# A change to a kernel

A Trainium2 kernel in raw Bass. Each change is traced through the code before it is run; then its result is given, and at the end why.

## The inputs

From the reference program:

~~~python
D_MODEL = 1024
BATCH = 1
SEQ = 128
DEPTH = 2
DEC_BATCH = 1
DEC_SEQ = 256
PAST_LEN = 128
GRID_W = 64
MIX_W = D_MODEL
NA_HEADS = 8
NA_HD = MIX_W // 2 // NA_HEADS
NA_W = NA_HEADS * NA_HD
NA_KH = 8
NA_KW = 16
NA_QCB = 16
NA_KCB = 32
CTX_QBLK = 128
GDN_HEADS = 4
GDN_DK = MIX_W // 2 // GDN_HEADS
GDN_DV = GDN_DK
GDN_W = GDN_HEADS * GDN_DV
CONV_K = 5
GDN_CHUNK = 64
ROPE_BASE = 10000.0
N_GROUPS = 4
EXP_PER_GROUP = 4
N_EXPERTS = N_GROUPS * EXP_PER_GROUP
TOP_K = 2
EXPERT_FF = D_MODEL // 2
EPS = 1e-6
N_IN = 3 * NA_W + 4 * GDN_W + 4 * GDN_HEADS
SPLITS = (NA_W, 2 * NA_W, 3 * NA_W, 3 * NA_W + 3 * GDN_W, 3 * NA_W + 4 * GDN_W, 3 * NA_W + 4 * GDN_W + 2 * GDN_HEADS)
kernel_name = "hybrid_na_gdn_hmoe_diffusion_step"
F32 = jnp.float32
~~~

The reference program's inputs, by name, type and shape:

~~~text
x_prompt: float32 [1, 128, 1024]
x_sample: float32 [1, 256, 1024]
c: float32 [1, 1024]
cache_k: float32 [1, 2, 128, 8, 64]
cache_v: float32 [1, 2, 128, 8, 64]
state_ssm: float32 [1, 2, 2, 4, 128, 128]
c_ctx: float32 [1024]
ada_w: float32 [2, 1024, 6144]
ada_b: float32 [2, 6144]
norm1_g: float32 [2, 1024]
norm2_g: float32 [2, 1024]
w_in: float32 [2, 1024, 3600]
w_out: float32 [2, 1024, 1024]
na_qn_g: float32 [2, 64]
na_kn_g: float32 [2, 64]
na_rpb: float32 [2, 8, 15, 31]
gdn_conv_w: float32 [2, 5, 1536]
gdn_a_log: float32 [2, 2, 4]
gdn_dt_bias: float32 [2, 2, 4]
gdn_norm_g: float32 [2, 128]
moe_w_rg: float32 [2, 1024, 4]
moe_b_rg: float32 [2, 4]
moe_w_re: float32 [2, 1024, 16]
moe_b_re: float32 [2, 16]
moe_w1: float32 [2, 16, 1024, 512]
moe_w3: float32 [2, 16, 1024, 512]
moe_w2: float32 [2, 16, 512, 1024]
~~~

## The kernel

This version passes the check below. Parts that the changes do not touch are left out, as marked.

~~~python
from contextlib import ExitStack
import concourse.bass as bass
import numpy as np
from concourse import mybir
ALU = mybir.AluOpType
ACT = mybir.ActivationFunctionType
F32 = mybir.dt.float32
BF16 = mybir.dt.bfloat16
I32 = mybir.dt.int32
U32 = mybir.dt.uint32
AX = mybir.AxisListType.X
P = 128
D = 1024
KC = D // P
CTX, LAT, PAST = 128, 256, 128
TOK = CTX + LAT
TILES = TOK // P
STREAM = [0, 1, 1]
DEPTH = 2
HEADS, HD = 8, 64
GRID_W, ROWS, NA_KW = 64, LAT // 64, 16
RPB_H, RPB_W = 15, 31
GH, GD = 4, 128
# ... lines 24 to 26 left out
EXPERTS, GROUPS, PER = 16, 4, 4
EPS = 1e-6
BIG = 1.0e30
SLAB = 4096
N_ADA, N_WIN, N_OUT = 12, 7, 2
EARLY = 4
PRE_SLOTS = 5
WIN_ORDER = [6, 3, 4, 5, 0, 1, 2]
WIN_SLOTS = [4, 1, 0, 3, 4, 3, 4]
LATE_SLOTS = [3, 4]
MOE_SLOTS = [0, 1, 2, 5, 3, 4]
# ... lines 38 to 43 stand in the diff
RULE_AT = 4
SHARE = 4
BLOCK = 32
BLOCKS = P // BLOCK
MATS = TILES * GH
N_FIRST, N_SMALL = DEPTH + 2, 2 * DEPTH + 5
# ... lines 50 to 52 left out
def constants():
# ... lines 54 to 62 left out
    half = GD // 2
# ... lines 64 to 82 left out
    at, where, cols = 0, {}, []
# ... lines 84 to 89 left out
def pre_slabs():
    out = []
    for l in range(DEPTH):
# ... lines 93 to 95 left out
        first = [("ada", 0, i) for i in range(EARLY)] if l == 0 else []
        out.append(first + [("win", l, j) for j in WIN_ORDER] + ada + [("wout", l, j) for j in range(N_OUT)])
    return out
def mixing_plan(slabs):
    products, rows_at, cols_at = [[[] for _ in range(POINTS)] for _ in range(3)]
    first, last = 2, POINTS - 3
# ... lines 102 to 112 left out
def expert_plan():
    last = {r: max(s for s in range(UNITS) if r in quad_experts(s)) for r in range(QUAD)}
# ... lines 115 to 121 left out
    for what, n in phases:
# ... lines 123 to 131 left out
    for i, slab in enumerate(needed):
# ... lines 133 to 135 left out
        else:
            old, phase = given_back[i - 6]
# ... lines 138 to 145 left out
    def __call__(self, sem, more=1):
# ... lines 147 to 160 left out
def program(nc, x_prompt, x_sample, c, cache_k, cache_v, state_ssm, c_ctx, ada_w, ada_b, norm1_g,
            norm2_g, w_in, w_out, na_qn_g, na_kn_g, na_rpb, gdn_conv_w, gdn_a_log, gdn_dt_bias,
            gdn_norm_g, moe_w_rg, moe_b_rg, moe_w_re, moe_b_re, moe_w1, moe_w3, moe_w2, tables,
            y_prompt, y_sample, new_k, new_v, new_state, where, CAP=CAPACITY):
    OVER = (TOK + CAP - 1) // CAP - 1
    ctx = ExitStack()
    with ctx:
        def sb(name, shape, dt=F32):
            return ctx.enter_context(nc.sbuf_tensor(name, shape, dt))
        def sem(name):
            return ctx.enter_context(nc.semaphore(name))
        bank = [ctx.enter_context(nc.psum_tensor(f"bank{i}", [P, 512], F32)) for i in range(8)]
# ... lines 173 to 175 left out
        expert_dram = nc.dram_tensor("expert_dram", [(1 + OVER) * EXPERTS * CAP, D], F32, kind="Internal").ap()
        const = sb("const", list(tables.shape))
        ring = sb("ring", [P, PRE_SLOTS, SLAB])
        x = sb("x", [P, TILES, D])
        hT = sb("hT", [P, KC, TOK])
# ... lines 181 to 194 left out
        idx_row = sb("idx_row", [P, TILES, 2], U32)
        most = sb("most", [1, 1], I32)
        tokid_b = sb("tokid_b", [P, TILES, 2], BF16)
        arena = sb("arena", [P, ARENA])
        def tab(name):
            at, shape = where[name]
            size = int(np.prod(shape))
            flat = const[:, at:at + size]
            if len(shape) == 1:
                return flat
            names = "abcd"[:len(shape)]
            return flat.rearrange(f"p ({' '.join(names)}) -> p {' '.join(names)}",
                                  **{k: int(v) for k, v in zip(names, shape)})
        at_now = [0]
        def take(n, reset=None):
            if reset is not None:
                at_now[0] = reset
            at_now[0] += n
            assert at_now[0] <= ARENA, at_now[0]
            return arena[:, at_now[0] - n:at_now[0]]
        ident, one_col = tab("ident"), tab("one")
        ones = one_col.broadcast_to([P, P])
        rows = take(3 * P, 0).rearrange("p (r n) -> p r n", r=3)
        gq = take(3 * 1536, 0).rearrange("p (t s h d) -> p t s h d", t=TILES, s=3, h=GH)
        zg = take(3 * 512).rearrange("p (t n) -> p t n", t=TILES)
        z = take(3 * 512, 6144).rearrange("p (t n) -> p t n", t=TILES)
        pT = z.rearrange("p t n -> p (t n)").rearrange("p (b n) -> p b n", b=2)
        v_sb = take(3 * 512).rearrange("p (t n) -> p t n", t=TILES)
        v_past = take(512)
        qT = take(4 * TOK).rearrange("p (h n) -> p h n", h=4)
# ... lines 225 to 231 stand in the diff
        turn_a = take(256, 16128).rearrange("p (h n) -> p h n", h=2)
        junk_c = take(768, 15360).rearrange("p (b t n) -> p b t n", b=2, t=TILES)
        CW = 2 + CTX + 2 + 2 + LAT + 2
        CO = CW - 4
        conv_in = take(2 * CW, 9728).rearrange("p (b n) -> p b n", b=2)
        conv_acc = take(2 * CO).rearrange("p (b n) -> p b n", b=2)
        decay_m = take(1024, 18432).rearrange("p (b h n) -> p b h n", b=2, h=GH)
        weighed = take(2 * MATS * P, 16384).rearrange("p (d m n) -> p d m n", d=2, m=MATS)
        k_past = take(512, 14848)
        bias = [take(4 * BIAS_ROWS * GRID_W, at).rearrange("p (h r n) -> p h r n", h=4, r=BIAS_ROWS) for at in (19456, 13312)]
        junk_g = k_past.rearrange("p (h n) -> p h n", h=GH)
        gate1 = [take(1024, 9728), take(1024, 12288)]
        work = ring[:, 0:3, :].rearrange("p s n -> p (s n)")
# ... lines 245 to 250 left out
        turn_b = work[:, 12032:12288].rearrange("p (h n) -> p h n", h=2)
        def by_head(a):
            return a.rearrange("p (b h n) -> p b h n", b=2, h=GH)
        rest = by_head(work[:, 3072:4096])
# ... lines 255 to 260 stand in the diff
        silu_a = take(1024).rearrange("p (b n) -> p b n", b=2)
        h_e = take(1024).rearrange("p (b n) -> p b n", b=2)
        hT_e = take(1024).rearrange("p (b k n) -> p b k n", b=2, k=4)
        y_e = take(2048).rearrange("p (b n) -> p b n", b=2)
        diag2 = take(TILES * P, at_now[0] - 2048).rearrange("p (t n) -> p t n", t=TILES)
# ... lines 266 to 277 stand in the diff
            assert at_small[0] <= N_SCRAP
            return small[:, at_small[0] - n:at_small[0]]
        def smt(n):
            return sm(TILES * n).rearrange("p (t n) -> p t n", t=TILES)
# ... lines 282 to 286 left out
        ba, beta, decay, ga, gabs, ea = smt(16), smt(8), smt(8), smt(8), smt(8), sm(8)
        qss, qr = smt(8), smt(8)
        neg_max, row_sum = smt(8), smt(8)
        gexp = sm(6 * MATS).rearrange("p (d w m) -> p d w m", d=2, w=3)
        n_exp = sm(2 * MATS).rearrange("p (d m) -> p d m", d=2)
        n_beta = smt(8)
        oss, orr = sm(12).rearrange("p (t n) -> p t n", t=TILES), sm(12).rearrange("p (t n) -> p t n", t=TILES)
# ... lines 294 to 300 stand in the diff
        flags = sm(2 * BATCHES).rearrange("p (s n) -> p s n", s=2)
        flag_now = sm(2)
        consts_in, rows_in, weights_in, x_in = map(sem, ("consts_in", "rows_in", "weights_in", "x_in"))
        gates_in = sem("gates_in")
        dve_step, act_step, pool_step = map(sem, ("dve_step", "act_step", "pool_step"))
# ... lines 306 to 322 left out
        decay_rhs, decay_kept, gsum_ready, gexp_ready = map(sem, ("decay_rhs", "decay_kept", "gsum_ready", "gexp_ready"))
        raw_ready, raw_out, raw_in = sem("raw_ready"), sem("raw_out"), sem("raw_in")
        solved, solved_out, solved_in, zeroed = map(sem, ("solved", "solved_out", "solved_in", "zeroed"))
        raw_out_b, raw_in_b, solved_t_in = sem("raw_out_b"), sem("raw_in_b"), sem("solved_t_in")
        pool_scaled = sem("pool_scaled")
        state_in, state_out = sem("state_in"), sem("state_out")
        osq_ready = sem("osq_ready")
        og_ready = sem("og_ready")
        tok_stored = sem("tok_stored")
# ... lines 332 to 347 stand in the diff
        spare = [expert_sems(f"over{l}") for l in range(DEPTH)]
        spare_in = [[sem(f"over{l}_in{i}") for i in range(6)] for l in range(DEPTH)]
        def slot(s):
            return ring[:, s, :] if s < PRE_SLOTS else slot5
        def wide(s):
            return slot(s).rearrange("p (k n) -> p k n", k=KC)
# ... lines 354 to 365 left out
            for i, name in enumerate(slabs):
                pre_slot[name] = place_of(slabs, i)
                held[pre_slot[name]] += 1
                pre_turn[name] = held[pre_slot[name]]
# ... lines 370 to 376 stand in the diff
                     and held_last[0] % QUAD in quad_experts(p[1] % UNITS)]
# ... lines 378 to 383 stand in the diff
            n = Counts()
            jobs = {"dve": 0, "act": 0, "ada": 0}
            def dve_bank(*name):
                b = jobs["dve"]
                jobs["dve"] += 1
# ... lines 389 to 391 left out
                return bank[b % 3]
            def act_bank(*name):
                b = jobs["act"]
# ... lines 395 to 399 left out
            def mm(out, lhsT, rhs, start=True, stop=True):
                return nc.tensor.matmul(out, lhsT, rhs, start=start, stop=stop)
# ... lines 402 to 414 left out
            def ada_product(slab):
                arrived(pe, *slab)
                at = jobs["ada"] % SHARE
                if at == 0 and jobs["ada"]:
                    pe.wait_ge(ada_taken, jobs["ada"] // SHARE)
                w = wide(pre_slot[slab])
                first = 2 * (SHARE - 1 - at)
# ... lines 422 to 438 left out
            for l in range(DEPTH):
# ... lines 440 to 522 left out
                def decay_sums(j):
                    pe.wait_ge(decay_rhs, n(decay_rhs))
                    b = act_bank("dt", l, j)
                    mm(b[:], tab(("gt", "lt")[j % 2]), flat(decay_m[:, j % 2])).then_inc(for_act, 1)
# ... lines 527 to 607 left out
                def weigh(step):
# ... lines 609 to 613 left out
                    for i in range(0, n_heads, 2):
                        for q, v in enumerate(values):
                            for j in range(2):
                                h = h0 + i + j
                                at = (3 * j + (q if t else i // 2)) * P
# ... lines 619 to 834 left out
                def turn_tokens(s, n, j):
                    for half in range(2):
                        tr4(bank[half], x_e[:, j, half * 512:(half + 1) * 512]).then_inc(s["transposed"], 1)
                def up(b, j, s_, w):
                    for k in range(KC):
                        for u, (r, _) in enumerate(strips(s_)):
                            at = slice(STRIP * u, STRIP * (u + 1))
                            last = mm(b[at, :], xT_e[:, j, k, at], wide(w[r])[:, k, :], k == 0, k == KC - 1)
                    return last
                def down(half, j, s_, w):
                    for k in range(4):
                        for u, (r, _) in enumerate(strips(s_)):
                            at = slice(STRIP * u, STRIP * (u + 1))
# ... lines 848 to 859 left out
                def run_batches(l):
                    first, end = l * BATCHES, (l + 1) * BATCHES
                    def tokens(n):
                        pe.wait_ge(es["gathered"][n % 2], 16 * (n // 2 + 1))
                        turn_tokens(es, n, n % 2)
                    def h_cols(n):
                        pe.wait_ge(es["h"], n + 1)
                        tr4(bank[4], h_e[:, n % 2, :]).then_inc(es["hTp"], 1)
                    def results(n):
                        w = batch_slabs(l, n - first, 2)
                        pe.wait_ge(es["hT"], n + 1)
                        for half in range(2):
                            if n:
                                pe.wait_ge(es["y"], n * 2 + half - 1)
                            down(half, n % 2, (n - first) % UNITS, w).then_inc(es["y_full"], 1)
                    tokens(first)
                    for n in range(first, end):
                        s_ = (n - first) % UNITS
                        if n > first:
                            h_cols(n - 1)
                        w = batch_slabs(l, n - first, 0)
                        pe.wait_ge(es["xT"], n * 2 + 2)
                        up(bank[2], n % 2, s_, w).then_inc(es["a_full"], 1)
                        if n + 1 < end:
                            tokens(n + 1)
                        w = batch_slabs(l, n - first, 1)
# ... lines 886 to 894 stand in the diff
                            n = q * UNITS + (again * BATCHES + s_)
                            r0 = quad_experts(s_)[0]
                            w = [{r: MOE_SLOTS[2 * m + r - r0] for r in quad_experts(s_)} for m in range(3)]
                            pe.wait_ge(s["gathered"][0], n * 16 + 16)
# ... lines 899 to 902 left out
                            up(bank[2], 0, s_, w[0]).then_inc(s["a_full"], 1)
                            up(bank[3], 0, s_, w[1]).then_inc(s["b_full"], 1)
                            pe.wait_ge(s["h"], n + 1)
                            tr4(bank[4], h_e[:, 0, :]).then_inc(s["hTp"], 1)
                            pe.wait_ge(s["hT"], n + 1)
                            for half in range(2):
                                down(half, 0, s_, w[2]).then_inc(s["y_full"], 1)
                            pe.wait_ge(s["y"], n * 2 + 2)
                pe.wait_ge(act_emptied, jobs["act"])
# ... lines 912 to 924 stand in the diff
            sp.dma_start(rows[0:96, 0, :], ada_b.rearrange("l (j p) -> (l j) p", p=P)).then_inc(rows_in, 16)
            sp.dma_start(rows[96:112, 0, :], norm1_g.rearrange("l (k p) -> (l k) p", p=P)).then_inc(rows_in, 16)
            sp.dma_start(rows[112:128, 0, :], norm2_g.rearrange("l (k p) -> (l k) p", p=P)).then_inc(rows_in, 16)
            sp.dma_start(rows[0:120, 1, :], gdn_conv_w.rearrange("l t (f p) -> (l t f) p", p=P)).then_inc(rows_in, 16)
# ... lines 929 to 957 left out
            def store_y(s, n, j, row):
                sp.wait_ge(s["y"], n * 2 + 2)
                dst = expert_dram.rearrange("(b r) n -> r b n", r=P)[:, bass.ds(row, 1)]
                sp.dma_start(dst, y_e[:, j, :].unsqueeze(1)).then_inc(s["y_stored"][j], 16)
            for l in range(DEPTH):
                def bias_rows(half):
                    for row in range(2):
                        for h in range(4):
                            at = ((l * HEADS + 4 * half + h) * RPB_H + 5 - row) * RPB_W + NA_KW - GRID_W
                            src = bass.AP(na_rpb.tensor, at, [[1, GRID_W], [RPB_W, BIAS_ROWS], [1, GRID_W]])
                            sp.dma_start(bias[half][row * GRID_W:(row + 1) * GRID_W, h], src).then_inc(bias_in[half], 16)
                def blocks_out():
                    sp.wait_ge(raw_ready, 3 * (l + 1))
                    for b in range(BLOCKS):
                        at = slice(BLOCK * b, BLOCK * (b + 1))
                        sp.dma_start(raw_dram[0, MATS * b:MATS * (b + 1)].rearrange("m (j i) -> j m i", j=BLOCK),
                                     inv[at, 0, :, at]).then_inc(raw_out, 16)
                    sp.wait_ge(raw_out, 64 * (l + 1))
                    sp.dma_start(sub_v[0:48], raw_dram[0]).then_inc(raw_in, 16)
                def blocks_back():
# ... lines 978 to 983 left out
                    for d in range(2):
                        for b in range(BLOCKS):
                            at = slice(BLOCK * b, BLOCK * (b + 1))
                            src = inv_dram[d, 0, MATS * b:MATS * (b + 1)].rearrange("m (j i) -> j m i", j=BLOCK)
                            sp.dma_start(inv[at, d, :, at], src).then_inc(solved_in, 16)
# ... lines 989 to 994 left out
                    sp.dma_start(wide(pre_slot[name]), src).then_inc(slab_in[pre_slot[name]], 16)
                for i, name in enumerate(PRE[l]):
                    if l and i < len(AHEAD):
# ... lines 998 to 1003 stand in the diff
                        sp.wait_ge(es["y_full"], 2 * BATCHES * l)
                    load_slab(name)
                    if name == ("win", 0, 3):
# ... lines 1007 to 1028 left out
                        slab_done([name for name in PRE[l] if pre_slot[name] == s][-1])
                    load(slab)
                for phase in PHASES:
                    what, n_ = phase
# ... lines 1033 to 1054 stand in the diff
                            for s_ in range(UNITS):
                                n_ = q * UNITS + (again * BATCHES + s_)
                                for m in range(3):
                                    for o, r in enumerate(quad_experts(s_)):
                                        put(2 * m + o, m, q * QUAD + (l * EXPERTS + r), spare_in[l][2 * m + o])
                                store_y(s, n_, 0, q * UNITS + ((again + 1) * BATCHES + s_))
                                sp.wait_ge(s["y_stored"][0], n_ * 16 + 16)
                                sp.sem_inc(s["go"])
                    for _, j in AHEAD:
                        if l + 1 < DEPTH:
                            load_slab(("win", l + 1, j))
            for t in range(TILES):
                sp.wait_ge(x_ready, TILES * (2 * DEPTH - 1) + t + 1)
                dst = y_prompt[0] if t == 0 else y_sample[0, (t - 1) * P:t * P]
                sp.dma_start(dst, x[:, t, :]).then_inc(out_stored, 16)
            sp.wait_ge(out_stored, 16 * TILES)
# ... lines 1071 to 1077 stand in the diff
            def filled(*name):
                act.wait_ge(for_act, job[name])
                return bank[4 + (job[name] - 1) % 3]
            def link(ins):
                ins.then_inc(act_step, 1)
                act.wait_ge(act_step, n(act_step))
            def f(out, in_, func=ACT.Copy, **kw):
                return nc.scalar.activation(out, in_, func, **kw)
# ... lines 1086 to 1089 left out
            def squares(l, which, t, half=None):
# ... lines 1091 to 1093 left out
                if half is None:
                    f(junk1, x[:, t, :], ACT.Square, accum_out=ss[:, t, 0:1]).then_inc(ss_ready, 1)
# ... lines 1096 to 1112 left out
            for l in range(DEPTH):
# ... lines 1114 to 1149 left out
                def conv_back(c):
# ... lines 1151 to 1158 left out
                    f(gq[:, :, c // 4, c % 4, :], b[:, 0:TOK].rearrange("p (t n) -> p t n", t=TILES)).then_inc(act_emptied, 1)
# ... lines 1160 to 1162 left out
                for c in range(12):
# ... lines 1164 to 1167 left out
                    f(conv_in[:, c % 2, CTX + 6:CTX + 6 + LAT], b[:, CTX:TOK]).then_inc(act_emptied, 1)
# ... lines 1169 to 1210 left out
                f(kT[:, :, TOK:512], b[:].rearrange("p (h n) -> p h n", h=4)).then_inc(act_emptied, 1)
                def probs(step):
                    t, h0, n_heads = STEPS[step]
                    for i, (no, heads_) in enumerate(jobs_of(step)):
                        b = filled("score", l, no)
                        act.wait_ge(s_ready, N_SCORES * l + no + 1)
                        for j, h in enumerate(heads_):
                            at, keys = (j * P, CTX) if t == 0 else (0, LAT + PAST)
# ... lines 1219 to 1228 left out
                def attended(t):
                    act.wait_ge(pv_done, N_STEPS * l + [s for s in range(N_STEPS) if STEPS[s][0] == t][-1] + 1)
                    f(hT[:, 0:4, t * P:(t + 1) * P], bank[7][:].rearrange("p (k n) -> p k n", k=4)).then_inc(o_na_ready, 1)
                def mixed_T(name, t, k0):
                    b = filled(name, l, t)
                    f(hT[:, k0:k0 + 4, t * P:(t + 1) * P], b[:].rearrange("p (k n) -> p k n", k=4)).then_inc(act_emptied, 1)
# ... lines 1235 to 1297 left out
                def tokens_T(s, n_, j, once=False):
                    for half in range(2):
# ... lines 1300 to 1302 left out
                        f(xT_e[:, j, 4 * half:4 * half + 4, :],
                          bank[half][:].rearrange("p (k n) -> p k n", k=4)).then_inc(s["xT"], 1)
                def silu(s, n_, j, once=False):
# ... lines 1306 to 1308 left out
                    f(silu_a[:, j, :], bank[2][:], ACT.Silu).then_inc(s["silu"], 1)
                def h_T(s, n_, j):
                    act.wait_ge(s["hTp"], n_ + 1)
                    f(hT_e[:, j, :, :], bank[4][:].rearrange("p (k n) -> p k n", k=4)).then_inc(s["hT"], 1)
                first, end = l * BATCHES, (l + 1) * BATCHES
                tokens_T(es, first, first % 2, first < 2)
                for n_ in range(first, end):
                    if n_ > first:
                        h_T(es, n_ - 1, (n_ - 1) % 2)
# ... lines 1318 to 1323 stand in the diff
                with act.If(top > CAP):
                    for again in range(OVER):
                        with act.Fori(0, EXPERTS // QUAD) as q:
                            for s_ in range(UNITS):
                                n_ = q * UNITS + (again * BATCHES + s_)
# ... lines 1329 to 1332 left out
        def _(dve):
# ... lines 1334 to 1341 left out
            def link(ins):
                ins.then_inc(dve_step, 1)
                dve.wait_ge(dve_step, n(dve_step))
            def tt(out, a, b, op=ALU.mult):
                return vec.tensor_tensor(out, a, b, op)
            def ts(out, a, s1, s2=None, op0=ALU.mult, op1=None):
                if op1 is None:
                    return vec.tensor_scalar(out, a, s1, None, op0)
                return vec.tensor_scalar(out, a, s1, s2, op0, op1)
            def stt(out, a, s, b, op0, op1):
                return vec.scalar_tensor_tensor(out, a, s, b, op0, op1)
# ... lines 1353 to 1364 left out
            def inverse_root(dst, src, scale, done=None):
# ... lines 1366 to 1370 left out
                for step in range(3):
                    link(tt(t, y, y))
                    link(stt(t, t, -0.5, v, ALU.mult, ALU.mult))
                    ins = stt(dst if step == 2 else y, t, 1.5, y, ALU.add, ALU.mult)
                    if step == 2 and done:
                        ins.then_inc(done, 1)
# ... lines 1377 to 1379 left out
            def token_scale(l, which, t):
                dve.wait_ge(ss_ready, 9 * l + (t + 1 if which == 1 else 5 + 2 * t))
                v, y, r = v_now, y_now, t_now
                if which == 1:
                    link(ts(v, ss[:, t, 0:1], D * EPS, op0=ALU.add))
                else:
                    link(stt(v, ss[:, t, 0:1], D * EPS, ss[:, t, 1:2], ALU.add, ALU.add))
                link(ts(y.bitcast(I32), v.bitcast(I32), 1, op0=ALU.logical_shift_right))
                link(ts(y.bitcast(I32), y.bitcast(I32), -1.0, float(0x5f3759df), ALU.mult, ALU.add))
                for three in (-3.0, -12.0, -768.0):
                    link(stt(r, y, y, v, ALU.mult, ALU.mult))
# ... lines 1391 to 1396 stand in the diff
            def ada_row(slab):
                no = slab_job[slab][1]
                dve.wait_ge(ada_full, no)
                vec.tensor_copy(mrow[:, (no // SHARE - 1) % 2, :], bank[3][:]).then_inc(ada_taken, 1)
            def ada_col(slab):
# ... lines 1402 to 1404 left out
                tt(mods[:, layer, 4 * i:4 * i + 4 * SHARE, :].rearrange("p (i q) s -> p i q s", q=4),
                   b[:, 0:8 * SHARE].rearrange("p (q i s) -> p i q s", q=4, s=2),
                   cols[:, 0, 48 * layer + 4 * i:48 * layer + 4 * i + 4 * SHARE].rearrange("p (i q) -> p i q", q=4)
                   .unsqueeze(3).broadcast_to([P, SHARE, 4, 2]), ALU.add).then_inc(dve_emptied, 1)
# ... lines 1409 to 1416 left out
            for l in range(DEPTH):
# ... lines 1418 to 1451 left out
                stt(gabs, ga, -1.0, ga, ALU.mult, ALU.max).then_inc(gates_x, 1)
                link(ts(ga, ga, 0.0, op0=ALU.max))
                def gates():
# ... lines 1455 to 1459 left out
                    ts(n_beta, beta, -1.0).then_inc(gates_ready, 1)
# ... lines 1461 to 1466 left out
                def head_lengths():
                    dve.wait_ge(sq_ready, l + 1)
                    inverse_root(flat(qr), flat(qss), 1.0)
                    ts(qr[:, :, 0:4], qr[:, :, 0:4], GD ** -0.5).then_inc(qr_ready, 1)
# ... lines 1471 to 1480 left out
                def lengths_and_turn(t):
                    qk = gq[:, t, 0:2].rearrange("p s h d -> p (s h) d")
                    ins = tt(qk, qk, over(qr[:, t, :], GD))
                    if t:
# ... lines 1485 to 1493 left out
                        ins = tt(x2, turn[:, 2], turn[:, 0], ALU.add)
                    ins.then_inc(gq_normed, 1)
                for c in range(12):
# ... lines 1497 to 1500 left out
                    for tap in range(CONV):
# ... lines 1502 to 1506 left out
                        else:
                            stt(acc, src[:, tap:tap + CO], w, acc, ALU.mult, ALU.add).then_inc(conv_ready, 1)
# ... lines 1509 to 1525 left out
                def qk_norm(j):
# ... lines 1527 to 1533 left out
                    stt(dst3, dst3, (HD ** -0.5, 1.0)[which], heads(head_g[:, l, which, :], HEADS),
                        ALU.mult, ALU.mult).then_inc(zn_ready, 1)
                def head_products(t):
# ... lines 1537 to 1550 left out
                    ts(n_exp[:, :, GH * t:GH * t + GH], gexp[:, :, 0, GH * t:GH * t + GH], -1.0).then_inc(raw_ready, 1)
# ... lines 1552 to 1596 left out
                def turns(step):
# ... lines 1598 to 1603 left out
                    tt(turn_a, heads(tab("flip") if t else ident, 2), over(sums[:, 0:2], P)).then_inc(turn_ready, 1)
# ... lines 1605 to 1624 left out
                def rule(k):
# ... lines 1626 to 1657 left out
                    elif k == 7:
# ... lines 1659 to 1665 left out
                        for d in range(2):
# ... lines 1667 to 1669 left out
                            tt(acc, acc, b[:], ALU.add).then_inc(dve_emptied, 1)
# ... lines 1671 to 1688 left out
                    elif k == 10:
                        for d in range(2):
# ... lines 1691 to 1693 left out
                            tt(acc, acc, b[:], ALU.add).then_inc(dve_emptied, 1)
# ... lines 1695 to 1712 left out
                dve.wait_ge(act_emptied, job["gate", l, 1, 1, 1])
                def out_half(t, j):
# ... lines 1715 to 1720 left out
                    tt(part, part, silu_a[:, j, :], ALU.add).then_inc(x_ready if j else x_half, 1)
                first_4, first_16 = tab("first")[:, EXPERTS - 4:EXPERTS], tab("first")
                def best_group(t):
                    b = filled("logits", l, t)
                    lg4, oh, top, t3_ = lg[:, t, 0:4], oh_g[:, t, :], m_g[:, t:t + 1], t3[:, t:t + 1]
                    tt(lg[:, t, :], b[:, 0:20], b_rt[:, l, :], ALU.add).then_inc(dve_emptied, 1)
# ... lines 1727 to 1731 left out
                def best_experts(t):
# ... lines 1733 to 1742 left out
                    tt(chosen[:, t, :], choice[:, t, 0, :], choice[:, t, 1, :], ALU.add).then_inc(routed, 1)
# ... lines 1744 to 1764 left out
                stt(place, b[:, 0:48].rearrange("p (t n) -> p t n", t=TILES), 1.0, chosen, ALU.add,
                    ALU.mult).then_inc(dve_emptied, 1)
                dve.wait_ge(dve_emptied, job["place", l])
                def count():
# ... lines 1769 to 1771 left out
                    vec.tensor_copy(most[:], t1[0:1, :]).then_inc(counted, 1)
                def lists(s, first, offset, behind_first=None):
                    def link(ins):
                        ins.then_inc(s["step"], 1)
                        dve.wait_ge(s["step"], n(s["step"]))
                    link(ts(shifted, place, -float(offset + 1), op0=ALU.add))
                    def take_list(group):
                        dve.wait_ge(s["list_full"], first // 4 + group + 1)
                        link(vec.tensor_copy(pair_f[:, 0:2 * UNITS], bank[6 + group % 2][:, 0:2 * UNITS]))
                        pf = pair_f[:, 0:2 * UNITS].rearrange("p (e c) -> p e c", c=2)
                        stt(idx[:, UNITS * group:UNITS * (group + 1)], pf[:, :, 1], float(P), pf[:, :, 0],
                            ALU.mult, ALU.add).then_inc(s["list_taken"], 1)
                        dve.wait_ge(s["list_taken"], first // 4 + group + 1)
                        ts(flags[:, 0, UNITS * group:UNITS * (group + 1)], pf[:, :, 1], 0.0, op0=ALU.is_equal)
                        link(ts(flags[:, 1, UNITS * group:UNITS * (group + 1)], pf[:, :, 1], 0.0, op0=ALU.is_gt))
                    for group in range(4):
                        for t in range(TILES):
                            ins = tt(sel[group % 2][:, t, :].rearrange("p (e n) -> p e n", e=4), heads(tab("slot")[:, 0:CAP], 4),
                                     over(shifted[:, t, 4 * group:4 * group + 4], CAP), ALU.is_equal)
                        ins.then_inc(s["sel"], 1)
# ... lines 1792 to 1800 left out
                link(ts(m_1, r_exp[:, :, 4], 1.0, op0=ALU.add))
                link(vec.reciprocal(m_1, m_1))
                link(tt(w_tok[:, :, 0], t3, m_1))
                link(tt(w_tok[:, :, 1], w_tok[:, :, 0], r_exp[:, :, 4]))
                link(stt(t16, heads(tab("row0"), TILES), float(CAP), place, ALU.mult, ALU.add))
                for again in range(1, OVER + 1):
                    link(ts(shifted, place, float(again * CAP + 1), float((EXPERTS - 1) * CAP), ALU.is_ge, ALU.mult))
                    link(tt(t16, t16, shifted, ALU.add))
# ... lines 1809 to 1815 stand in the diff
                    if not once:
                        dve.wait_ge(s["hTp"], n_ - 1)
                    tt(h_e[:, j, :], silu_a[:, j, :], bank[3][:]).then_inc(s["h"], 1)
                def latent_gate(flag):
                    return ts(row_gate, gate2[:, 1, :], flag, op0=ALU.mult)
                def context_gate(flag):
                    return stt(row_gate, gate2[:, 0, :], flag, row_gate, ALU.mult, ALU.add)
                def row_gates(c_):
                    if l or c_:
                        dve.wait_ge(es["y"], 2 * (l * BATCHES + c_))
                    link(latent_gate(flags[:, 1, c_:c_ + 1]))
                    link(context_gate(flags[:, 0, c_:c_ + 1]))
                def spare_row_gates(s, n_, c_):
                    vec.tensor_copy(flag_now, flags[:, :, bass.ds(c_, 1)]).then_inc(s["gate"], 1)
                    dve.wait_ge(s["gate"], n_ * 3 + 1)
                    latent_gate(flag_now[:, 1:2]).then_inc(s["gate"], 1)
                    dve.wait_ge(s["gate"], n_ * 3 + 2)
                    context_gate(flag_now[:, 0:1]).then_inc(s["gate"], 1)
                    dve.wait_ge(s["gate"], n_ * 3 + 3)
                def result(s, n_, j, once=False):
# ... lines 1836 to 1842 stand in the diff
                for n_ in range(first, end):
                    product(es, n_, n_ % 2, n_ < 2)
# ... lines 1845 to 1853 stand in the diff
                        lists(spare[l], again * EXPERTS, (again + 1) * CAP)
                        with dve.Fori(0, EXPERTS // QUAD) as q:
                            for s_ in range(UNITS):
                                n_ = q * UNITS + (again * BATCHES + s_)
# ... lines 1858 to 1861 left out
            for t in range(TILES):
                combined(DEPTH - 1, t)
        @block.gpsimd
        def _(pool):
            n = Counts()
            gp = nc.gpsimd
            def link(ins):
                ins.then_inc(pool_step, 1)
                pool.wait_ge(pool_step, n(pool_step))
            def tt(out, a, b, op=ALU.mult):
                return gp.tensor_tensor(out, a, b, op)
            pool.wait_ge(consts_in, 16)
            for l in range(DEPTH):
# ... lines 1875 to 1879 left out
                def mask_bias(half):
                    pool.wait_ge(bias_in[half], 128 * (l + 1))
                    rows_ = bias[half].rearrange("p h r n -> p (h r) n")
                    tt(rows_, rows_, heads(tab("window"), 4 * BIAS_ROWS), ALU.add).then_inc(bias_ready, 1)
# ... lines 1884 to 1894 left out
                for b in range(BLOCKS):
                    at = slice(BLOCK * b, BLOCK * (b + 1))
                    pool.dma_start(raw_dram[1, MATS * b:MATS * (b + 1)].rearrange("m (j i) -> j m i", j=BLOCK),
                                   inv[at, 1, :, at]).then_inc(raw_out_b, 16)
# ... lines 1899 to 1913 left out
                for d in range(2):
                    for b in range(BLOCKS):
                        if b != (3, 0)[d]:
                            at, c0 = slice(BLOCK * b, BLOCK * (b + 1)), BLOCK * (b % 2)
                            src = inv_dram[d, 1, MATS * b:MATS * (b + 1)].rearrange("m (j i) -> j m i", j=BLOCK)
                            pool.dma_start(inv_t[d][at, :, c0:c0 + BLOCK], src).then_inc(solved_t_in, 16)
# ... lines 1920 to 1929 left out
                first, end = l * BATCHES, (l + 1) * BATCHES
                for n_ in range(first, end):
                    c_ = n_ - first
                    if c_ % UNITS == 0:
                        pool.wait_ge(es["list_taken"], l * EXPERTS // QUAD + c_ // UNITS + 1)
                    if n_ >= 2:
                        pool.wait_ge(es["transposed"], n_ * 2 - 2)
                    pool.sem_inc(es["gathering"])
                    pool.indirect_dma_start(
                        out=x_e[:, n_ % 2, :], out_offset=None, in_=tok_dram,
                        in_offset=bass.IndirectOffsetOnAxis(ap=idx[:, c_:c_ + 1], axis=0)).then_inc(es["gathered"][n_ % 2], 16)
                def gather_rows(rows_):
                    for t in range(TILES):
                        for c_, dst in enumerate((y_first, y_second)):
                            pool.indirect_dma_start(
                                out=dst[:, t, :], out_offset=None, in_=expert_dram[0:rows_, :],
                                in_offset=bass.IndirectOffsetOnAxis(ap=idx_row[:, t, c_:c_ + 1], axis=0)
                            ).then_inc(y_in[t], 16)
                pool.wait_ge(counted, l + 1)
                top = pool.value_load(most[0:1, 0:1])
                with pool.If(top > CAP):
                    s = spare[l]
                    for again in range(OVER):
                        pool.wait_ge(s["list_taken"], (again + 1) * EXPERTS // QUAD)
                        with pool.Fori(0, EXPERTS // QUAD) as q:
                            for s_ in range(UNITS):
                                n_ = q * UNITS + (again * BATCHES + s_)
# ... lines 1957 to 1963 stand in the diff
                    pool.wait_ge(s["go"], OVER * BATCHES + 1)
# ... lines 1965 to 1972 stand in the diff
_OUTS = [(1, CTX, D), (1, LAT, D), (1, DEPTH, CTX, HEADS, HD), (1, DEPTH, CTX, HEADS, HD),
         (1, DEPTH, 2, GH, GD, GD)]
def kernel(**inputs):
    import concourse.bacc as _bacc
# ... lines 1977 to 1991 left out
~~~

## The check

Each version is built for the chip and then run in the instruction-level simulator with its race detector on. The run must end, and the outputs must be finite and agree with the reference within bounds. A version can fail by a data race, a semaphore race, a deadlock, NaN or inf, wrong values, a read of memory that it has not written, or a refusal by the build. The simulator fills memory that was never written with NaN and refuses most reads of bytes that still belong to an earlier tile.

## Change 1, to the kernel above

~~~diff
--- before.py
+++ after.py
@@ -38,6 +38,8 @@
 STRIP, UNITS, QUAD = 32, 3, 4
 CAPACITY = STRIP * UNITS
 BATCHES = EXPERTS * UNITS // QUAD
+LAST = (BATCHES - 1) * P
+STORED = [(BATCHES - b) // 2 for b in range(2)]
 STEPS = [(0, 0, 4), (0, 4, 4)] + [(t, h, 2) for t in (1, 2) for h in range(0, HEADS, 2)]
 N_STEPS = len(STEPS)
 POINTS = 2 * N_STEPS + 2
@@ -225,7 +227,7 @@
         kT = take(4 * 512).rearrange("p (h n) -> p h n", h=4)
         turn = take(1536, 11288).rearrange("p (b h a n) -> p b h a n", b=3, h=8, a=2)
         diag1 = take(TILES * P, 11400).rearrange("p (t n) -> p t n", t=TILES)
-        junk1 = take(1024)
+        junk1 = take(1024, 13312)
         z_k = take(3 * 512, 13312).rearrange("p (t n) -> p t n", t=TILES)
         sq = take(1024, 15360).rearrange("p (b n) -> p b n", b=2)
         p_sb = take(768, 15360)
@@ -255,6 +257,9 @@
         state_c = by_head(work[:, 7168:8192])
         k_end, state, v_new = by_head(sub_v), by_head(sub_x), by_head(sub_t)
         o_acc = [gq[:, t, 0] for t in range(TILES)]
+        hT_flat = hT.rearrange("p k n -> p (k n)")
+        late_T = hT_flat[:, 0:768].rearrange("p (t c n) -> p t c n", t=TILES, c=2)
+        late_w = hT_flat[:, 768:1152].rearrange("p (t n) -> p t n", t=TILES)
         slot5 = take(SLAB, 0)
         x_e = take(2048).rearrange("p (b n) -> p b n", b=2)
         xT_e = take(2048).rearrange("p (b k n) -> p b k n", b=2, k=KC)
@@ -266,12 +271,12 @@
         junk2 = take(512)
         take(2048 - TILES * P - 512)
         sel = [a[:, 0:TILES * 2 * CAP].bitcast(BF16).rearrange("p (t n) -> p t n", t=TILES)
-               for a in (take(768), y_e[:, 1, :])]
+               for a in (take(768), hT_flat[:, 1152:1920])]
         gate2 = take(2048).rearrange("p (s n) -> p s n", s=2)
         tok_sb = take(3072).rearrange("p (t n) -> p t n", t=TILES)
         row_gate = take(1024)
-        y_second = take(3072, SLAB).rearrange("p (t n) -> p t n", t=TILES)
-        y_first = take(3072).rearrange("p (t n) -> p t n", t=TILES)
+        y_first = slot5[:, 0:3072].rearrange("p (t n) -> p t n", t=TILES)
+        y_second = ring[:, 2, 0:3072].rearrange("p (t n) -> p t n", t=TILES)
         at_small = [0]
         def sm(n):
             at_small[0] += n
@@ -294,7 +299,7 @@
         lg, r_exp = smt(20), smt(5)
         m_g, m_1, m_2, t3 = (sm(TILES) for _ in range(4))
         oh_g, v16, t16 = smt(4), smt(16), smt(16)
-        w_tok, rowf = smt(2), smt(2)
+        w_tok, rowf, late, late_at = smt(2), smt(2), smt(2), smt(2)
         choice = sm(96).rearrange("p (t c n) -> p t c n", t=TILES, c=2)
         chosen, place, shifted = smt(16), smt(16), smt(16)
         pair_f, t1 = sm(8), sm(1)
@@ -332,16 +337,16 @@
         router_x, router_e = sem("router_x"), sem("router_e")
         routed, counted = sem("routed"), sem("counted")
         y_in = [sem(f"y_in{t}") for t in range(TILES)]
+        late_ready, late_full, late_in, direct_full = map(sem, ("late_ready", "late_full", "late_in", "direct_full"))
         out_stored = sem("out_stored")
         def expert_sems(tag):
             names = ("step",
                      "sel", "list_full", "list_taken",
-                     "gathering",
                      "transposed", "xT",
                      "a_full", "b_full", "silu", "h",
-                     "hTp", "hT", "y_full", "y") + (() if tag == "moe" else ("idx_copied", "go", "gate"))
+                     "hTp", "hT", "y_full", "y") + (("gathering",) if tag == "moe" else ("idx_copied", "go", "gate"))
             s = {k: sem(f"{tag}_{k}") for k in names}
-            s["gathered"] = [sem(f"{tag}_gathered{b}") for b in range(2)]
+            s["gathered"] = [sem(f"{tag}_gathered{b}") for b in range(2 if tag == "moe" else 1)]
             s["y_stored"] = [sem(f"{tag}_y_stored{b}") for b in range(2)]
             return s
         es = expert_sems("moe")
@@ -370,7 +375,7 @@
         def arrived(eng, *name):
             eng.wait_ge(slab_in[pre_slot[name]], 16 * pre_turn[name])
         PHASES, LOADS, PLACE, TURN, HELD = expert_plan()
-        AHEAD = [(("a", BATCHES - 1), 3), (("b", BATCHES - 1), 6)]
+        AHEAD = [(("y", BATCHES - 2), 6), (("y", BATCHES - 1), 3)]
         for phase, j in AHEAD:
             held_last = [slab for slab, _ in LOADS if MOE_SLOTS[PLACE[slab]] == WIN_SLOTS[WIN_ORDER.index(j)]][-1]
             users = [p for p in PHASES if p[0] == "aby"[held_last[1]] and p[1] // UNITS == held_last[0] // QUAD
@@ -378,6 +383,7 @@
             assert PHASES.index(phase) >= PHASES.index(users[-1])
         slab_job = {}
         job = {}
+        direct_banks = {}
         block = ctx.enter_context(nc.Block())
         @block.tensor
         def _(pe):
@@ -886,9 +892,25 @@
                         up(bank[3], n % 2, s_, w).then_inc(es["b_full"], 1)
                         if n > first:
                             results(n - 1)
+                        if n == first + 2:
+                            late_cols()
                     h_cols(end - 1)
                     results(end - 1)
-                    pe.wait_ge(es["y"], 2 * end)
+                def late_cols():
+                    pe.wait_ge(late_ready, l + 1)
+                    for t in range(TILES):
+                        for c_ in range(2):
+                            last = mm(bank[5][:, t * P:(t + 1) * P], late_T[:, t, c_, :], ident, c_ == 0, c_ == 1)
+                    last.then_inc(late_full, 1)
+                def direct():
+                    pe.wait_ge(late_in, l + 1)
+                    for t in range(TILES):
+                        pair = (3, 7) if t == 2 else ((jobs["dve"] + t) % 3, 4 + (jobs["act"] + t) % 3)
+                        direct_banks[l, t] = [bank[i] for i in pair]
+                        for half in range(2):
+                            pe.wait_ge(es["y"], 2 * (l + 1) * BATCHES - 1 + half)
+                            mm(direct_banks[l, t][half][:], late_w[:, t, :],
+                               y_e[:, (BATCHES - 1) % 2, half * 512:(half + 1) * 512]).then_inc(direct_full, 1)
                 def run_spare(s, slab_sems, again):
                     with pe.Fori(0, EXPERTS // QUAD) as q:
                         for s_ in range(UNITS):
@@ -912,13 +934,15 @@
                 lists(es, l * EXPERTS)
                 pe.wait_ge(dve_emptied, jobs["dve"])
                 pe.wait_ge(ada_taken, jobs["ada"] // SHARE)
-                run_batches(l)
                 pe.wait_ge(counted, l + 1)
                 top = pe.value_load(most[0:1, 0:1])
+                run_batches(l)
                 with pe.If(top > CAP):
+                    pe.wait_ge(es["y"], 2 * (l + 1) * BATCHES)
                     for again in range(OVER):
                         lists(spare[l], again * EXPERTS)
                         run_spare(spare[l], spare_in[l], again)
+                direct()
         @block.sync
         def _(sp):
             n = Counts()
@@ -998,6 +1022,7 @@
                         continue
                     if l and i == len(AHEAD):
                         sp.wait_ge(y_in[TILES - 1], 32 * l)
+                        sp.wait_ge(es["y"], 2 * BATCHES * l)
                     if held_before(PRE[l], i):
                         slab_done(held_before(PRE[l], i))
                     elif l:
@@ -1033,22 +1058,25 @@
                     freed = [slab for slab, phase in LOADS[6:] if phase == (what, n_)]
                     n_ += l * BATCHES
                     ahead = [j for at, j in AHEAD if at == phase and l + 1 < DEPTH]
+                    if what == "y" and n_ < (l + 1) * BATCHES - 1:
+                        store_y(es, n_, n_ % 2, n_ - l * BATCHES)
                     if freed or ahead:
                         sp.wait_ge(es[{"a": "a_full", "b": "b_full", "y": "y_full"}[what]], 2 * n_ + 2 if what == "y" else n_ + 1)
                     for slab in freed:
                         load(slab)
-                    if phase == AHEAD[0][0]:
+                    if phase == ("a", BATCHES - 1):
                         sp.wait_ge(counted, l + 1)
                         top = sp.value_load(most[0:1, 0:1])
                     if ahead:
                         with sp.If(top < CAP + 1):
                             load_slab(("win", l + 1, ahead[0]))
-                    if what == "y":
-                        store_y(es, n_, n_ % 2, n_ - l * BATCHES)
                 with sp.If(top > CAP):
                     s = spare[l]
                     for b in range(2):
-                        sp.wait_ge(es["y_stored"][b], 16 * (l + 1) * BATCHES // 2)
+                        sp.wait_ge(es["y_stored"][b], 16 * (l + 1) * STORED[b])
+                    sp.wait_ge(es["y"], 2 * (l + 1) * BATCHES)
+                    sp.dma_start(expert_dram[LAST:LAST + P, :], y_e[:, (BATCHES - 1) % 2, :]).then_inc(s["y_stored"][1], 16)
+                    sp.wait_ge(s["y_stored"][1], 16)
                     sp.sem_inc(s["go"])
                     for again in range(OVER):
                         with sp.Fori(0, EXPERTS // QUAD) as q:
@@ -1071,7 +1099,7 @@
             sp.wait_ge(kv_stored, 32 * DEPTH)
             sp.wait_ge(state_out, 32 * DEPTH)
             for b in range(2):
-                sp.wait_ge(es["y_stored"][b], 16 * DEPTH * BATCHES // 2)
+                sp.wait_ge(es["y_stored"][b], 16 * DEPTH * STORED[b])
         @block.scalar
         def _(act):
             n = Counts()
@@ -1318,6 +1346,9 @@
                     silu(es, n_, n_ % 2, n_ < 2)
                     if n_ + 1 < end:
                         tokens_T(es, n_ + 1, (n_ + 1) % 2, n_ < 1)
+                    if n_ == first + 2:
+                        act.wait_ge(late_full, l + 1)
+                        f(late_w, bank[5][:, 0:TOK].rearrange("p (t n) -> p t n", t=TILES)).then_inc(late_in, 1)
                 h_T(es, end - 1, (end - 1) % 2)
                 act.wait_ge(counted, l + 1)
                 top = act.value_load(most[0:1, 0:1])
@@ -1391,6 +1422,11 @@
                     link(stt(y, r, three, y, ALU.add, ALU.mult))
                 ts((diag1, diag2)[which - 1][:, t, :], ident, y, -(D ** 0.5) / 8192, ALU.mult, ALU.mult).then_inc(scale_ready, 1)
             def combined(l, t):
+                for half in range(2):
+                    at = slice(half * 512, (half + 1) * 512)
+                    dve.wait_ge(direct_full, 6 * l + 2 * t + half + 1)
+                    ins = tt(x[:, t, at], direct_banks[l, t][half][:], x[:, t, at], ALU.add)
+                link(ins)
                 dve.wait_ge(y_in[t], 32 * (l + 1))
                 link(stt(x[:, t, :], y_first[:, t, :], w_tok[:, t, 0:1], x[:, t, :], ALU.mult, ALU.add))
                 stt(x[:, t, :], y_second[:, t, :], w_tok[:, t, 1:2], x[:, t, :], ALU.mult, ALU.add).then_inc(x_ready, 1)
@@ -1809,7 +1845,17 @@
                 for c_ in range(2):
                     link(tt(choice[:, :, c_, :], choice[:, :, c_, :], t16))
                     link(vec.reduce_sum(rowf[:, :, c_], choice[:, :, c_, :], AX))
-                link(ts(idx_row[:], rowf, -1.0, op0=ALU.add))
+                link(ts(late_at, rowf, -float(LAST + 1), op0=ALU.add))
+                for t in range(TILES):
+                    for c_ in range(2):
+                        ins = ts(late_T[:, t, c_, :], tab("slot"), late_at[:, t, c_:c_ + 1], w_tok[:, t, c_:c_ + 1],
+                                 ALU.is_equal, ALU.mult)
+                ins.then_inc(late_ready, 1)
+                dve.wait_ge(late_ready, l + 1)
+                link(ts(late, late_at, 0.0, op0=ALU.is_lt))
+                link(stt(late, late_at, float(P), late, ALU.is_ge, ALU.add))
+                link(tt(w_tok, w_tok, late))
+                link(stt(idx_row[:], rowf, -1.0, late, ALU.add, ALU.mult))
                 def product(s, n_, j, once=False):
                     dve.wait_ge(s["silu"], n_ + 1)
                     dve.wait_ge(s["b_full"], n_ + 1)
@@ -1836,7 +1882,7 @@
                     for half in range(2):
                         dve.wait_ge(s["y_full"], n_ * 2 + (half + 1))
                         if not once:
-                            dve.wait_ge(s["y_stored"][j], 16 * (n_ // 2))
+                            dve.wait_ge(s["y_stored"][j], 16 * (n_ // 2 - (l if j else 0)))
                         c0 = half * 512
                         tt(y_e[:, j, c0:c0 + 512], bank[6 + half][:], row_gate[:, c0:c0 + 512]).then_inc(s["y"], 1)
                 first, end = l * BATCHES, (l + 1) * BATCHES
@@ -1845,9 +1891,9 @@
                     if n_ > first:
                         row_gates(n_ - 1 - first)
                         result(es, n_ - 1, (n_ - 1) % 2, n_ < 3)
+                top = dve.value_load(most[0:1, 0:1])
                 row_gates(BATCHES - 1)
                 result(es, end - 1, (end - 1) % 2)
-                top = dve.value_load(most[0:1, 0:1])
                 with dve.If(top > CAP):
                     for again in range(OVER):
                         dve.wait_ge(spare[l]["go"], again * BATCHES + 1)
@@ -1957,7 +2003,7 @@
                                 pool.wait_ge(s["go"], n_ + 1)
                                 gp.tensor_copy(idx_now[:, 0:1], idx[:, bass.ds(q * UNITS + s_, 1)]).then_inc(s["idx_copied"], 1)
                                 pool.wait_ge(s["idx_copied"], n_ + 1)
-                                pool.sem_inc(s["gathering"])
+                                pool.sem_inc(es["gathering"])
                                 pool.indirect_dma_start(
                                     out=x_e[:, 0, :], out_offset=None, in_=tok_dram,
                                     in_offset=bass.IndirectOffsetOnAxis(ap=idx_now[:, 0:1], axis=0)).then_inc(s["gathered"][0], 16)
@@ -1965,8 +2011,8 @@
                     gather_rows((1 + OVER) * EXPERTS * CAP)
                 with pool.If(top < CAP + 1):
                     for b in range(2):
-                        pool.wait_ge(es["y_stored"][b], 16 * (l + 1) * BATCHES // 2)
-                    gather_rows(EXPERTS * CAP)
+                        pool.wait_ge(es["y_stored"][b], 16 * (l + 1) * STORED[b])
+                    gather_rows(LAST)
 _INS = ["x_prompt", "x_sample", "c", "cache_k", "cache_v", "state_ssm", "c_ctx", "ada_w", "ada_b", "norm1_g",
         "norm2_g", "w_in", "w_out", "na_qn_g", "na_kn_g", "na_rpb", "gdn_conv_w", "gdn_a_log", "gdn_dt_bias",
         "gdn_norm_g", "moe_w_rg", "moe_b_rg", "moe_w_re", "moe_b_re", "moe_w1", "moe_w3", "moe_w2"]
~~~

### Trace

1. Hunks in order.
   - New constants `LAST`, `STORED`.
   - `junk1` moves to arena 13312.
   - `late_T`, `late_w` and `sel[1]` are placed in `hT`.
   - `y_first` goes to `slot5`, `y_second` to ring slot 2.
   - Small tiles `late`, `late_at`.
   - Semaphores: four added, `gathering` and one `gathered` dropped per spare set.
   - `AHEAD` phases change; `direct_banks` is new.
   - PE gains `late_cols` (bank 5) and `direct`; the `counted` load moves earlier.
   - SP gains a wait on `es["y"]`, reorders `store_y`, and stores the last batch only on overflow.
   - ACT copies bank 5 to `late_w`.
   - DVE: `combined` adds PSUM halves, late masks are built, the `y_stored` count changes, the value load moves.
   - Pool: `gathering` increments and `gather_rows(LAST)`.

2. Constants. BATCHES = 16*3/4 = 12, LAST = 11*128 = 1408, STORED = [6, 5]. Slot 0 stores n = 0,2,..,10, six stores. Slot 1 stores 1,3,..,9, five. `16 * (n_ // 2 - (l if j else 0))` gives 80 for n=11 (five stores), 96 for n=12 (six in slot 0), 80 for n=13 and 96 for n=15 after n=13's store. The final SP waits are 192 and 160. All are exact.

3. Row arithmetic. `rowf` is one-based, so `late_at` = row - 1408. Row 1408 gives 0 and row 1535 gives 127; both match `tab("slot")`, which is zero-based because `shifted` subtracts offset+1. `late` is 1 for late_at < 0 or >= 128, else 0. A late choice gets index 0 and weight 0; row 0 of `expert_dram` was stored by batch 0, so 0 times a finite value. An overflow row is at least 96+1440 = 1536, so late_at >= 128. `w_tok` is read into `late_T` before `dve.wait_ge(late_ready, l + 1)` and masked after it. The index stays below 1408 for `gather_rows(LAST)`.

4. The matmuls. `late_cols` takes [token, slot] as lhsT and `ident` as rhs, giving [slot, token], 3*128 fp32 = 1536 bytes of bank 5. The groups run one after another, and a start clears only bits, so finished columns keep data. `direct` contracts over slots: lhsT `late_w[:, t]`, rhs 512 columns of `y_e[:, 1]`. (12-1)%2 = 1 and 23%2 = 1, so the slot agrees in both layers.

5. Do the gathers land on weights batch 11 still reads? Pool waits for y_stored of batches 10 and 9 only. PE order is a11, b11, y10, y11, so only y11's slabs matter. Units use experts {0,1}, {1,2}, {2,3}. The plan's inner lines are left out; replaying first-need order against give-back order with six places, the last quad ends A3 in place 1, B2 in 5, B3 in 3, Y1 in 2, Y2 in 0, and Y3 in 4 (A2's place, given back at a11). Through `MOE_SLOTS` these are slots 1, 4, 5, 2, 0, 3. This agrees with the old `AHEAD` (slot 1 free at a11, slot 4 at b11). y11 reads slots 0 and 3; slot 5 was last read at b11, slot 2 at y10. The store of y10 follows both, and the gather follows the store. Closed.

6. `AHEAD`. j=6 goes to slot 4 after y10, j=3 to slot 1 after y11; both follow the last users, so the assertion holds. `top` is loaded at a11, before either.

7. Can `store_y` before the loads lock up? At y_n SP waits for DVE result(n), which follows product(n+1), needing A and B of n+1. Those slabs load at phases earlier than y_n: for n=2, A0' and A1' come at a2, B0' and B1' at b2. For n=10, a11 and b11 slabs are present. Y3 loads at a11. No cycle.

8. `late_cols` at first+2 comes after results(first+1). ACT waits `late_full` only after silu(first+2) and tokens_T(first+3), everything PE needs before it. DVE raises `late_ready` before its first product. No cycle. Bank 5 is idle in batches: they use 0,1,2,3,4,6,7, and earlier ACT jobs are drained by `pe.wait_ge(act_emptied, jobs["act"])`.

9. `direct` banks. t=0 and 1 use the next two DVE and ACT banks, t=2 uses 3 and 7. Half 0 waits y >= 23 (layer 1: 47), half 1 waits 24. Bank 7, which DVE result half 1 reads, is written only after 24; bank 3's product read precedes that. `late_in` orders the bank 5 copy. Could the next layer overwrite bank (jobs+1)%3 before `combined(l, 1)` reads it? That depends on left-out lines; nothing printed contradicts the choice.

10. `combined` waits 6l+2t+half+1, six increments per layer, in PE order. Each add has one PSUM input, legal on VectorE. The link on half 1 follows half 0 on a strict FIFO. PE is traced first, so `direct_banks` is filled.

11. Arena. y_e is 11264..13312; old `junk1` at 11784 would hit slot 1, still read by `direct`. New `junk1` 13312..14336 lies over sel[0] and gate2's start; the last gate read precedes `combined`, whose `x_ready` the square needs. `z_k` and `bias[1]` come later in the layer. `sel[1]` takes 576 of words 1152..1920, beside `late_w` 768..1152, so spare lists spare it. ACT refills `hT` only from PE jobs queued after `direct`; the Trainium skill says matmuls complete in program order. Before that, DVE has waited for logits and place; any other `hT` reader is left out.

12. SP's next-layer loads: `y_in` no longer implies batch 11 finished, and `sp.wait_ge(es["y"], 2 * BATCHES * l)` replaces that for gate2 and row_gate. Slots 0 and 3 are free by then.

13. Overflow path: SP stores slot 1 after y reaches 24(l+1), before the first `go`; spare results use slot 0, so slot 1 survives for `direct`. A waiter on `es["gathering"]` is not printed. Semaphores: +4 and -4, total unchanged. Small tiles grow 12 words; `N_SCRAP` is left out, so no sum can be formed. The early PE `counted` wait sits after its lists; DVE counts before its batches, and its value load still follows many linked steps.

14. Weighing: no certain fault appears. The riskiest new access is the gather into ring slot 2 and `slot5` while batch 11 runs, closed by the wait on `STORED` plus the slab placement of step 5. Residual doubt lies in the next layer's bank reuse and in hidden `hT` readers. The forecast is a pass.

Verdict before the run: it passes the check (chance of passing: 77 in 100).

### Result

The version passed the check. It also gave the right result on a Trainium2 chip.

## Why change 1 passed

A near version failed with a data race:

~~~text
RaceCondition: Single-core race (core 0)
WRITE(arena) without proper synchronization with prior op READ(arena) which is DVE instruction #733, but this WRITE is only synchronized with DVE instructions through #730. The current op is SDMA packets on HWDGE queue of SP (qSPDynamicHW) engines 0,1,2,3,4,5,6,7,8,9,10,11,12,13,14,15 (#145 on engine 0).
Prior Instruction I-12533 : DVE TensorTensor wait:S[moe_y_stored1]>=80 out=[dt.float32@arena_set+12288:[[20992, 128], [1, 512]]] in=[dt.float32@bank6_set:[[512, 128], [1, 512]], dt.float32@arena_set+19200:[[20992, 128], [1, 512]]] op=AluOpType.mult  update:S[moe_y]++1
[cut]
~~~

From that version to this one:

~~~diff
--- before.py
+++ after.py
@@ -1023,4 +1023,5 @@
                     if l and i == len(AHEAD):
                         sp.wait_ge(y_in[TILES - 1], 32 * l)
+                        sp.wait_ge(es["y"], 2 * BATCHES * l)
                     if held_before(PRE[l], i):
                         slab_done(held_before(PRE[l], i))
~~~

`y_in` used to imply that all batches were done, because the final gather waited for every store. Now `gather_rows(LAST)` waits only for `STORED`, stores up to batch 10. So `sp.wait_ge(y_in[TILES - 1], 32 * l)` can pass while DVE still computes batch 11. The line that keeps SP back is `sp.wait_ge(es["y"], 2 * BATCHES * l)`, 24 for l = 1: two halves times twelve batches.

The near version lacks only that line. In its message I-12533 writes arena word 12288, the start of slot 1 of `y_e`, and reads word 19200, the start of `row_gate`. Its wait for 80 on `moe_y_stored1` fits half 0 of batch 11 (16 * 5). Batch 13 has the same wait value, but the layer change makes batch 11 the likely one. The op reads words 19200 to 19711. The SP write is not named; likely it is the next layer's `bias_rows(0)`, since `bias[0]` starts at 19456.

In the old kernel, the y_stored waits before the gather covered batch 11 too, so `y_in` was enough. The deciding rule, from code and message: a DMA that overwrites arena words must be ordered after their last reader, and a gather's arrival shows nothing of another engine's work beyond what Pool had waited for before it.

The trace in hindsight. The forecast was right. Step 12 decided the risk that the near version exposes: it says `y_in` "no longer implies batch 11 finished" and names the added wait for `row_gate`. Step 14 ranked the gather into ring slot 2 and `slot5` as riskiest instead; no near run tests that. Steps 5 and 7 rest on a replay of plan lines left out. Step 9 left the next layer's bank reuse open, step 11 left other `hT` readers open, and step 13 left `N_SCRAP` and the waiter on `es["gathering"]` open. The result settles these for the paths that ran: the build had room and no race was reported. Whether the checked inputs took the overflow branch is not shown, so that branch is possibly not run.

To carry over. When the last batch is taken out of a store-and-gather chain, list every later write whose wait relied on that chain to cover the last batch, and check that each now waits for that batch, directly or through a later signal that follows it, before it overwrites a buffer the batch reads.
